# A change to a kernel

A Trainium2 kernel in Tile for eight cores. Each change is traced through the code before it is run; then its result is given, and at the end why.

## The inputs

From the reference program:

~~~python
D_MODEL = 1024
BATCH = 1
SEQ = 2048
DEPTH = 1
CHUNK = 64
N_MIXERS = 4
HEAD_DIM = 64
MIX_WIDTH = D_MODEL
MEM_LEN = 256
X_HEADS = 4
X_WIDTH = X_HEADS * HEAD_DIM
BRANCH_WIDTH = MIX_WIDTH + X_WIDTH
SG_BLOCK = 128
SG_GROUPS = 8
SG_GROUP_CH = MIX_WIDTH // SG_GROUPS
SWA_WINDOW = 128
SWA_Q_HEADS = MIX_WIDTH // HEAD_DIM
SWA_KV_HEADS = 2
SWA_GROUP = SWA_Q_HEADS // SWA_KV_HEADS
WINDOW_CHUNKS = SWA_WINDOW // CHUNK
BAND = (WINDOW_CHUNKS + 1) * CHUNK
REL_BUCKETS = 32
REL_MAX_DIST = 128
CONV_WIDTH = 31
SHORT_CONV_WIDTH = 3
D_FF = -(-8 * D_MODEL // (3 * 256)) * 256
DEEPNORM_ALPHA = (2 * DEPTH) ** 0.25
DEEPNORM_BETA = (8 * DEPTH) ** -0.25
LN_EPS = 1e-5
NEG_INF = -1e30
N_PER_TYPE = tuple(len(range(m, DEPTH, N_MIXERS)) for m in range(N_MIXERS))
kernel_name = 'hybrid_chunk_causal_interleaved_trunk'
_first_inputs = setup_float32
_narrow_inputs = setup_float32
~~~

The reference program's inputs, by name, type and shape, before any split over the cores:

~~~text
x: bfloat16 [1, 2048, 1024]
mem: bfloat16 [1, 256, 1024]
a_w_in: bfloat16 [1, 1024, 2304]
a_v_ln_g: bfloat16 [1, 1024]
a_v_ln_b: bfloat16 [1, 1024]
a_w_s: bfloat16 [1, 8, 128, 128]
a_b_s: bfloat16 [1, 8, 128]
b_w_in: bfloat16 [0, 1024, 1536]
b_sinks: bfloat16 [0, 16]
rel_bias: bfloat16 [32, 16]
c_w_in: bfloat16 [0, 1024, 2304]
c_conv_w: bfloat16 [0, 31, 1024]
c_conv_b: bfloat16 [0, 1024]
c_ln_g: bfloat16 [0, 1024]
c_ln_b: bfloat16 [0, 1024]
d_w_in: bfloat16 [0, 1024, 3328]
d_conv_w: bfloat16 [0, 3, 1024]
w_mem_kv: bfloat16 [1, 1024, 512]
w_o: bfloat16 [1, 1280, 1024]
ln1_g: bfloat16 [1, 1024]
ln1_b: bfloat16 [1, 1024]
ffn_w_in: bfloat16 [1, 1024, 5632]
ffn_w_down: bfloat16 [1, 2816, 1024]
ln2_g: bfloat16 [1, 1024]
ln2_b: bfloat16 [1, 1024]
~~~

## The kernel

This version passes the check below.

~~~python
import concourse.bass as bass
import concourse.tile as tile
from concourse import mybir
from concourse.libnrt import PhysicalAddress, logical_to_physical_core_id
from concourse.masks import make_identity
from concourse.replica_groups import get_dma_mask_from_physical
F32 = mybir.dt.float32
F32R = mybir.dt.float32r
BF16 = mybir.dt.bfloat16
AF = mybir.ActivationFunctionType
OP = mybir.AluOpType
AX = mybir.AxisListType
P = 128
ALPHA = 2.0 ** 0.25
EPS = 1e-5
GROUPS = [list(range(8))]
KT = 8
NF = 22
DFF = 2816
J0 = 6
NWARM = 5
PIECES = [(0, 64), (64, 64), (128, 64), (192, 32), (224, 32)]
def input_shard_spec():
    return {
        "x": (None, ("core_a", "core_b", "hbm"), None),
        "mem": (None, "core_a", None),
        "w_mem_kv": (None, None, ("core_b", "hbm")),
    }
def kernel(tc, ins, outs):
    nc = tc.nc
    out = outs[0]
    x, mem = ins["x"], ins["mem"]
    w_in = ins["a_w_in"][0].rearrange("(k p) n -> p k n", p=P)
    w_kv = ins["w_mem_kv"][0].rearrange("(p k) n -> p k n", p=P)
    w_o = ins["w_o"][0].rearrange("(k p) n -> p k n", p=P)
    w_f = ins["ffn_w_in"][0].rearrange("(k p) n -> p k n", p=P)
    w_d = ins["ffn_w_down"][0].rearrange("(k p) n -> p k n", p=P)
    with (
        tc.tile_pool(name="const", bufs=1) as cp,
        tc.tile_pool(name="act", bufs=1) as ap,
        tc.tile_pool(name="tmp", bufs=2) as tp,
        tc.tile_pool(name="wts", bufs=14) as wp,
        tc.tile_pool(name="mm", bufs=4, space=bass.MemoryType.PSUM) as pp,
        tc.tile_pool(name="acc", bufs=4, space=bass.MemoryType.PSUM) as pacc,
        tc.manual_schedule(),
    ):
        def wslot(name):
            return wp.tile([P, KT, 256], BF16, name=name, tag="w")
        def ps(shape, dt=F32, name="ps"):
            return pp.tile(shape, dt, name=name, tag="mm")
        def pa(shape, dt=F32, name="pa"):
            return pacc.tile(shape, dt, name=name, tag="acc")
        ident = cp.tile([P, P], BF16, name="ident")
        make_identity(nc, ident[:])
        ones = cp.tile([P, 512], BF16, name="ones")
        nc.vector.memset(ones[:], 1.0)
        mhalf = cp.tile([P, 1], F32, name="mhalf")
        nc.vector.memset(mhalf[:], -0.5)
        eps = cp.tile([P, 1], F32, name="eps")
        nc.vector.memset(eps[:], EPS)
        scr = cp.tile([P, 1], F32, name="scr")
        def preload(func):
            nc.scalar.activation(out=scr[:], in_=eps[:], func=func)
        preload(AF.Gelu_apprx_tanh)
        def load_in(c, parts=1):
            w = wslot(f"win{c}")
            n = KT // parts
            for i in range(parts):
                nc.sync.dma_start(out=w[:, i * n:(i + 1) * n, :], in_=w_in[:, i * n:(i + 1) * n, c * 256:(c + 1) * 256])
            return lambda k: w[:, k, :]
        x_sb = [ap.tile([P, 1024], BF16, name=f"x{t}") for t in range(2)]
        mem_sb = ap.tile([P, 1024], BF16, name="mem_sb")
        wkv_sb = ap.tile([P, KT, P], BF16, name="wkv_sb")
        ws_sb = ap.tile([P, 8, P], BF16, name="ws_sb")
        vgb = cp.tile([16, P], BF16, name="vgb")
        l1 = cp.tile([16, P], BF16, name="l1")
        bs_bc = cp.tile([P, 8, P], BF16, name="bs_bc")
        bc = {nm: cp.tile([P, 1024], BF16, name=nm + "_bc") for nm in ("ln1_g", "ln1_b")}
        bp = {(nm, w): cp.tile([P, w], BF16, name=f"{nm}_bp{w}") for nm in ("ln2_g", "ln2_b") for w in (512, 256)}
        def load_bc(nm):
            nc.sync.dma_start(out=bc[nm][:], in_=ins[nm][0:1, :].to_broadcast([P, 1024]))
        win = {}
        for t in range(2):
            nc.sync.dma_start(out=x_sb[t][:], in_=x[0, t * P:(t + 1) * P, :])
        win[4] = load_in(4, 2)
        win[5] = load_in(5, 2)
        nc.sync.dma_start(out=mem_sb[:], in_=mem[0])
        nc.sync.dma_start(out=vgb[0:8, :], in_=ins["a_v_ln_g"][0].rearrange("(g c) -> g c", c=P))
        nc.sync.dma_start(out=vgb[8:16, :], in_=ins["a_v_ln_b"][0].rearrange("(g c) -> g c", c=P))
        nc.sync.dma_start(out=wkv_sb[:], in_=w_kv)
        win[6] = load_in(6, 2)
        win[7] = load_in(7)
        nc.sync.dma_start(out=ws_sb[:], in_=ins["a_w_s"][0].rearrange("g (a r) j -> (g a) r j", r=8))
        warm = ps([P, 512], name="warm")
        for _ in range(NWARM):
            nc.tensor.matmul(warm[:], ones[:, 0:P], ones[:], start=True, stop=True)
        def transpose_rows(src, dst, cols):
            for h in range(2):
                tps = ps([P, 4, P], BF16, name="tps")
                for k in range(4):
                    nc.tensor.transpose(tps[:, k, :], src[:, 4 * h + k, :], ident[:])
                if h == 0:
                    nc.vector.tensor_copy(dst[h][:, :, cols], tps[:])
                else:
                    nc.scalar.copy(dst[h][:, :, cols], tps[:])
        def pair_tile(shape, name):
            return [ap.tile(shape, BF16, name=f"{name}{h}") for h in range(2)]
        def rstd_pool(mv):
            ve = tp.tile([P, 1], F32, name="ve", tag="ve")
            nc.gpsimd.tensor_scalar(out=ve[:], in0=mv[:, 1:2], scalar1=EPS, scalar2=None, op0=OP.add)
            rs = tp.tile([P, 1], F32, name="rs", tag="rs")
            nc.gpsimd.tensor_tensor(out=rs[:], in0=ve[:], in1=mhalf[:], op=OP.pow)
            return rs
        def aggr(st):
            mv = tp.tile([P, 2], F32, name="mv", tag="mv")
            nc.vector.bn_aggr(out=mv[:], in_=st[:].rearrange("p a b -> p (a b)"))
            return mv
        xT = pair_tile([P, 4, 256], "xT")
        z = [ap.tile([P, 1024], F32, name=f"z{t}", tag=f"ze{t}") for t in range(2)]
        def xTs(k, s):
            return xT[k // 4][:, k % 4, s]
        def rows(t):
            return slice(t * P, (t + 1) * P)
        def v_mm(pv, c, t, ks):
            for k in ks:
                nc.tensor.matmul(pv[:], xTs(k, rows(t)), win[4 + c](k), start=(k == 0), stop=(k == KT - 1))
        def v_gelu(pv, c, t):
            nc.scalar.activation(out=z[t][:, c * 256:(c + 1) * 256], in_=pv[:], func=AF.Gelu_apprx_tanh)
        def v_chunk(c, mid=None):
            pvs = [pa([P, 256], name="pv") for _ in range(2)]
            for ks in (range(0, 4), range(4, 8)) if c in (0, 2) else (range(8),):
                for t in range(2):
                    v_mm(pvs[t], c, t, ks)
                    if t == 0 and mid is not None:
                        mid()
            for t in range(2):
                v_gelu(pvs[t], c, t)
        for t in range(2):
            transpose_rows(x_sb[t][:].rearrange("p (k c) -> p k c", k=KT), xT, rows(t))
        v_chunk(0)
        memT = pair_tile([P, 4, P], "memT")
        v_chunk(1, lambda: transpose_rows(mem_sb[:].rearrange("p (c k) -> p k c", k=KT), memT, slice(0, P)))
        win[8] = load_in(8)
        win[0] = load_in(0)
        win[1] = load_in(1)
        nc.sync.dma_start(out=bs_bc[:], in_=ins["a_b_s"][:].rearrange("o g i -> o (g i)").to_broadcast([P, 1024]).rearrange("p (g i) -> p g i", g=8))
        for c in range(2, 4):
            win[c] = load_in(c)
        nc.sync.dma_start(out=l1[0:8, :], in_=ins["ln1_g"][0].rearrange("(g c) -> g c", c=P))
        nc.sync.dma_start(out=l1[8:16, :], in_=ins["ln1_b"][0].rearrange("(g c) -> g c", c=P))
        wo = []
        for c in range(5):
            w = wslot(f"wo{c}")
            v = w[:].rearrange("p a b -> p (a b)").rearrange("p (a b) -> p a b", a=2)
            nc.sync.dma_start(out=v, in_=w_o[:, 2 * c:2 * c + 2, :])
            wo.append(v)
        load_bc("ln1_g")
        load_bc("ln1_b")
        wf = {}
        for c in range(11):
            for half in range(2):
                w = wslot(f"wf{c}_{half}")
                nc.sync.dma_start(out=w[:], in_=w_f[:, :, half * DFF + c * 256: half * DFF + (c + 1) * 256])
                wf[c, half] = w
        wd = []
        for c in range(11):
            w = wslot(f"wd{c}")
            v = w[:].rearrange("p a b -> p (a b)").rearrange("p (a b) -> p a b", a=2)
            nc.sync.dma_start(out=v, in_=w_d[:, 2 * c:2 * c + 2, :])
            wd.append(v)
        for (nm, w), tile_ in bp.items():
            n = P * w // 1024
            for i in range(1024 // w):
                nc.sync.dma_start(out=tile_[n * i:n * i + n, :], in_=ins[nm][0:1, w * i:w * i + w].to_broadcast([n, w]))
        stv = [tp.tile([P, 2, 6], F32, name=f"stv{t}", tag=f"stv{t}") for t in range(2)]
        pkv = ps([P, P], name="pkv")
        for k in range(KT):
            nc.tensor.matmul(pkv[:], wkv_sb[:, k, :], memT[k // 4][:, k % 4, :], start=(k == 0), stop=(k == KT - 1))
        kvT = ap.tile([P, P], F32, name="kvT")
        nc.vector.tensor_copy(kvT[:], pkv[:])
        kvg = ap.tile([P, 8, P], F32, name="kvg")
        with tc.collective(replica_groups=GROUPS, shared_outs=[kvg[:]], sems=1) as cc:
            (recv,) = cc.sems
            inc = cc.remote_dma_broadcast_einops(kvg[:], kvT[:], remote_sem=recv, repeat="R p f -> S p R f")
            cc.wait_inc(recv, inc, acquire=[kvg[:]])
        for t in range(2):
            nc.vector.bn_stats(out=stv[t][:, 0, :], in_=z[t][:, 0:512])
        v_chunk(2)
        v_chunk(3)
        pcol = ps([P, 16], BF16, name="pcol")
        nc.tensor.transpose(pcol[:], vgb[:], ident[0:16, 0:16])
        vcol = cp.tile([P, 16], F32, name="vcol")
        nc.vector.tensor_copy(vcol[:], pcol[:])
        wT = ap.tile([P, 8, P], BF16, name="wT")
        wps = ps([P, 8, P], BF16, name="wps")
        for r in range(8):
            nc.tensor.transpose(wps[:, r, :], ws_sb[:, r, :], ident[:])
        nc.scalar.copy(wT[:].rearrange("j g (a r) -> j (g a) r", r=8), wps[:].rearrange("j r q -> j q r"))
        nc.gpsimd.memset(wT[64:128, :, 0:64], 0.0)
        zn = [ap.tile([P, 1024], BF16, name=f"zn{t}") for t in range(2)]
        mvs, rss = [], []
        for t in range(2):
            nc.vector.bn_stats(out=stv[t][:, 1, :], in_=z[t][:, 512:1024])
            mvs.append(aggr(stv[t]))
            rss.append(rstd_pool(mvs[t]))
        qT = ap.tile([P, 2, 256], F32R, name="qT")
        pq = ps([P, 2, 256], name="pq")
        T = ap.tile([P, 8, P], F32, name="T")
        for j in range(2):
            for k in range(KT):
                nc.tensor.matmul(pq[:, j, :], win[8](k)[:, j * P:(j + 1) * P], xTs(k, slice(0, 256)), start=(k == 0), stop=(k == KT - 1))
            pw = ps([P, 4, P], name="pw")
            nc.tensor.matmul(pw[:], ones[:, 0:P], wT[:, 4 * j:4 * j + 4, :], start=True, stop=True)
            for g in range(4 * j, 4 * j + 4):
                nc.scalar.activation(out=T[:, g, :], in_=pw[:, g % 4, :], func=AF.Identity, scale=vcol[:, 8 + g:9 + g])
        for t in range(2):
            nc.vector.tensor_scalar(out=zn[t][:], in0=z[t][:], scalar1=mvs[t][:, 0:1], scalar2=rss[t][:], op0=OP.subtract, op1=OP.mult)
        nc.vector.tensor_scalar(out=qT[:], in0=pq[:], scalar1=0.125, scalar2=None, op0=OP.mult)
        for hh in range(2):
            gs = slice(4 * hh, 4 * hh + 4)
            nc.gpsimd.tensor_tensor(out=T[:, gs, :], in0=T[:, gs, :], in1=bs_bc[:, gs, :], op=OP.add)
        uT = [ap.tile([P, 2, 256], BF16, name=f"uT{c}") for c in range(4)]
        br = [ap.tile([P, 2, 256], BF16, name=f"br{c}") for c in range(4)]
        bra = [ap.tile([P, 256], BF16, name=f"bra{j}") for j in range(2)]
        def u_mm(c, halves=(0, 1), pu=None):
            if pu is None:
                pu = pa([P, 2, 256], name="pu")
            for s in halves:
                for k in range(KT):
                    nc.tensor.matmul(pu[:, s, :], win[c](k)[:, s * P:(s + 1) * P], xTs(k, slice(0, 256)), start=(k == 0), stop=(k == KT - 1))
            return pu
        def u_gelu(c, pu):
            nc.scalar.activation(out=uT[c][:], in_=pu[:], func=AF.Gelu_apprx_tanh)
        def mix_mm(c):
            psv = ps([P, 2, 256], name="psv")
            for s in range(2):
                g = 2 * c + s
                for t in range(2):
                    nc.tensor.matmul(psv[:, s, rows(t)], zn[t][:, g * P:(g + 1) * P], wT[:, g, :], start=True, stop=True)
            return psv
        def mix_dve(c, psv):
            mt = tp.tile([P, 2, 256], F32, name="mt", tag="mt")
            for s in range(2):
                g = 2 * c + s
                nc.vector.scalar_tensor_tensor(out=mt[:, s, :].rearrange("p (a i) -> p a i", a=2), in0=psv[:, s, :].rearrange("p (a i) -> p a i", a=2), scalar=vcol[:, g:g + 1], in1=T[:, g:g + 1, :].to_broadcast([P, 2, P]), op0=OP.mult, op1=OP.add)
            nc.gpsimd.tensor_tensor(out=br[c][:], in0=mt[:], in1=uT[c][:], op=OP.mult)
        kT = ap.tile([P, 2, 2, P], F32R, name="kT")
        vT = ap.tile([P, 2, 2, P], BF16, name="vT")
        kvg_v = kvg[:].rearrange("p (a c) m -> p c a m", a=2)
        e = [ap.tile([P, 4, 256], F32, name=f"e{t}", tag=f"ze{t}") for t in range(2)]
        p = [[ap.tile([P, 2, 256], BF16, name=f"p{t}{par}", tag=f"pn{t}{par}") for par in range(2)] for t in range(2)]
        sm = [tp.tile([P, 4], F32, name=f"sm{t}", tag=f"sm{t}") for t in range(2)]
        nmx = [tp.tile([P, 4], F32, name=f"nmx{t}", tag=f"nmx{t}") for t in range(2)]
        def scores(t):
            pscs = [ps([P, 2, 256], name="psc") for _ in range(2)]
            for j in range(2):
                for par in range(2):
                    b0 = 64 * par
                    nc.tensor.matmul(pscs[par][:, j, :], qT[b0:b0 + 64, j, rows(t)], kT[b0:b0 + 64, j].rearrange("p a m -> p (a m)"), start=True, stop=True)
            return pscs
        def score_max(t, pscs):
            for par in range(2):
                nc.vector.reduce_max(out=nmx[t][:, 2 * par:2 * par + 2], in_=pscs[par][:], axis=AX.X, negate=True)
        def exps(t, pscs):
            for par in range(2):
                for j in range(2):
                    i = 2 * par + j
                    nc.scalar.activation(out=e[t][:, i, :], in_=pscs[par][:, j, :], func=AF.Exp, bias=nmx[t][:, i:i + 1], accum_out=sm[t][:, i:i + 1])
        def softmax_norm(t):
            ri = tp.tile([P, 4], F32, name="ri", tag="ri")
            nc.vector.reciprocal(out=ri[:], in_=sm[t][:])
            for i in range(4):
                nc.vector.tensor_scalar(out=p[t][i // 2][:, i % 2, :], in0=e[t][:, i, :], scalar1=ri[:, i:i + 1], scalar2=None, op0=OP.mult)
        pT = [ap.tile([P, 2, 2, 256], BF16, name=f"pT{par}") for par in range(2)]
        V = ap.tile([P, 2, 2, P], BF16, name="V")
        def p_transpose(t):
            for par in range(2):
                ptp = ps([P, 2, 2, P], BF16, name="ptp")
                for j in range(2):
                    for mc in range(2):
                        nc.tensor.transpose(ptp[:, j, mc, :], p[t][par][:, j, mc * P:(mc + 1) * P], ident[:])
                if par == 0:
                    nc.vector.tensor_copy(pT[par][:, :, :, rows(t)], ptp[:])
                else:
                    nc.scalar.copy(pT[par][:, :, :, rows(t)], ptp[:])
        def attn_out(j):
            pat = ps([P, 256], name="pat")
            for mc in range(2):
                for par in range(2):
                    nc.tensor.matmul(pat[64 * par:64 * par + 64, :], V[:, mc, j, 64 * par:64 * par + 64], pT[par][:, j, mc, :], start=(mc == 0), stop=(mc == 1))
            if j == 0:
                nc.vector.tensor_copy(bra[j][:], pat[:])
            else:
                nc.scalar.copy(bra[j][:], pat[:])
        pus = {}
        pus[0] = u_mm(0)
        u_gelu(0, pus[0])
        for c in range(2):
            psv = mix_mm(c)
            if c == 0:
                mix_dve(0, psv)
        pus[1] = u_mm(1)
        u_gelu(1, pus[1])
        preload(AF.Exp)
        mix_dve(1, psv)
        nc.vector.tensor_copy(kT[:], kvg_v[:, 0:2])
        scs = [scores(t) for t in range(2)]
        for t in range(2):
            score_max(t, scs[t])
            exps(t, scs[t])
        pus[2] = u_mm(2)
        nc.vector.tensor_copy(vT[:], kvg_v[:, 2:4])
        softmax_norm(0)
        u_gelu(2, pus[2])
        pus[3] = u_mm(3)
        u_gelu(3, pus[3])
        preload(AF.Silu)
        pvt = ps([P, 2, 2, P], BF16, name="pvt")
        for j in range(2):
            for a in range(2):
                nc.tensor.transpose(pvt[:, a, j, :], vT[:, j, a, :], ident[:])
        nc.vector.tensor_copy(V[:], pvt[:])
        mix_dve(2, mix_mm(2))
        softmax_norm(1)
        mix_dve(3, mix_mm(3))
        ya = [[None, None], [None, None]]
        KORD = list(range(10))
        def wo_mm(t, hh, ks):
            if ya[t][hh] is None:
                ya[t][hh] = pa([P, 512], name=f"ya{t}{hh}")
            for kt in ks:
                l = br[kt // 2][:, kt % 2, rows(t)] if kt < 8 else bra[kt - 8][:, rows(t)]
                nc.tensor.matmul(ya[t][hh][:], l, wo[kt // 2][:, kt % 2, hh * 512:(hh + 1) * 512], start=(kt == KORD[0]), stop=(kt == KORD[-1]))
        wo_mm(0, 0, KORD[:4])
        p_transpose(0)
        p_transpose(1)
        wo_mm(0, 1, KORD[:4])
        attn_out(0)
        attn_out(1)
        pcol2 = ps([P, 16], BF16, name="pcol2")
        nc.tensor.transpose(pcol2[:], l1[:], ident[0:16, 0:16])
        l1col = cp.tile([P, 16], F32, name="l1col")
        nc.vector.tensor_copy(l1col[:], pcol2[:])
        x1T = pair_tile([P, 4, 256], "x1T")
        n1 = [[ap.tile([P, 512], BF16, name=f"n1_{t}{hh}", tag=f"pn{t}{hh}") for hh in range(2)] for t in range(2)]
        r2 = [ap.tile([P, 1024], F32, name=f"r2_{t}", tag=f"ze{t}") for t in range(2)]
        def ytile(hh):
            return tp.tile([P, 512], F32, name="y", tag=f"y{hh}")
        st1 = [tp.tile([P, 2, 6], F32, name=f"st1_{t}", tag=f"st1_{t}") for t in range(2)]
        y1 = [[ytile(hh) for hh in range(2)] for t in range(2)]
        ln1mv = [None, None]
        def halves(hh):
            return slice(hh * 512, (hh + 1) * 512)
        def ln1_half(t, hh):
            nc.vector.scalar_tensor_tensor(out=y1[t][hh][:], in0=x_sb[t][:, halves(hh)], scalar=ALPHA, in1=ya[t][hh][:], op0=OP.mult, op1=OP.add)
            nc.vector.bn_stats(out=st1[t][:, hh, :], in_=y1[t][hh][:])
            if hh == 1:
                mv = aggr(st1[t])
                ln1mv[t] = (mv, rstd_pool(mv))
        def ln1_apply(t):
            mv, rs = ln1mv[t]
            for hh in range(2):
                nc.vector.tensor_scalar(out=n1[t][hh][:], in0=y1[t][hh][:], scalar1=mv[:, 0:1], scalar2=rs[:], op0=OP.subtract, op1=OP.mult)
        def x1_transpose(t, hhs=(0, 1)):
            for hh in hhs:
                tps = ps([P, 4, P], BF16, name="tps1")
                for k in range(4):
                    nc.tensor.transpose(tps[:, k, :], n1[t][hh][:, k * P:(k + 1) * P], ident[:])
                for k in range(4):
                    o_ = x1T[hh][:, k, rows(t)]
                    kk = 4 * hh + k
                    if hh == 0:
                        nc.vector.tensor_scalar(out=o_, in0=tps[:, k, :], scalar1=l1col[:, kk:kk + 1], scalar2=l1col[:, 8 + kk:9 + kk], op0=OP.mult, op1=OP.add)
                    else:
                        nc.scalar.activation(out=o_, in_=tps[:, k, :], func=AF.Identity, scale=l1col[:, kk:kk + 1], bias=l1col[:, 8 + kk:9 + kk])
        def residual(t):
            for hh in range(2):
                nc.gpsimd.tensor_tensor(out=r2[t][:, halves(hh)], in0=n1[t][hh][:], in1=bc["ln1_g"][:, halves(hh)], op=OP.mult)
            nc.gpsimd.tensor_tensor(out=r2[t][:], in0=r2[t][:], in1=bc["ln1_b"][:], op=OP.add)
        hT = ap.tile([P, NF, 256], BF16, name="hT")
        FK = [0, 4, 1, 5, 2, 6, 3, 7]
        def ffn_in(f, c0, n):
            c, s = f // 2, f % 2
            pf = ps([P, 2, n], name="pf")
            for half in range(2):
                for k in FK:
                    nc.tensor.matmul(pf[:, half, :], wf[c, half][:, k, s * P:(s + 1) * P], x1T[k // 4][:, k % 4, c0:c0 + n], start=(k == FK[0]), stop=(k == FK[-1]))
            sl = tp.tile([P, n], F32, name="sl", tag="sl")
            nc.scalar.activation(out=sl[:], in_=pf[:, 0, :], func=AF.Silu)
            nc.vector.tensor_tensor(out=hT[:, f, c0:c0 + n], in0=sl[:], in1=pf[:, 1, :], op=OP.mult)
        wo_mm(0, 0, KORD[4:])
        ln1_half(0, 0)
        wo_mm(0, 1, KORD[4:])
        ln1_half(0, 1)
        wo_mm(1, 0, KORD)
        wo_mm(1, 1, KORD[:4])
        ln1_apply(0)
        x1_transpose(0, (0,))
        ln1_half(1, 0)
        wo_mm(1, 1, KORD[4:6])
        x1_transpose(0, (1,))
        wo_mm(1, 1, KORD[6:])
        ln1_half(1, 1)
        ffn_in(0, 0, P)
        ffn_in(1, 0, P)
        ln1_apply(1)
        ffn_in(2, 0, P)
        ffn_in(3, 0, P)
        x1_transpose(1)
        for f in range(4, J0):
            ffn_in(f, 0, P)
        residual(0)
        residual(1)
        def width(j):
            return 1024 * PIECES[j][1] // P
        r2p = [ap.tile([P, width(j)], F32, name=f"r2p{j}") for j in range(len(PIECES))]
        def move_residual(j):
            r0, n = PIECES[j]
            w = width(j)
            for i in range(P // n):
                nc.scalar.dma_start(out=r2p[j][n * i:n * i + n, :], in_=r2[r0 // P][r0 % P:r0 % P + n, w * i:w * i + w])
        for f in range(J0):
            ffn_in(f, P, P)
        for f in range(J0, NF):
            ffn_in(f, 0, 256)
            if 10 <= f < 10 + len(PIECES):
                move_residual(f - 10)
        preload(AF.Sqrt)
        ev = [ap.tile([P, 8, width(j)], BF16, name=f"ev{j}") for j in range(len(PIECES))]
        def out_view(j, i):
            r0, n = PIECES[j]
            w = width(j)
            return out[0].rearrange("(r q) d -> q r d", r=8)[r0:r0 + n, :, w * i:w * i + w]
        def rstd_act(mv):
            sd = tp.tile([P, 1], F32, name="sd", tag="sd")
            nc.scalar.activation(out=sd[:], in_=mv[:, 1:2], func=AF.Sqrt, bias=eps[:])
            rs = tp.tile([P, 1], F32, name="rs2", tag="rs2")
            nc.vector.reciprocal(out=rs[:], in_=sd[:])
            return rs
        def down_piece(j):
            r0, n = PIECES[j]
            w = width(j)
            nt = P // n
            yd = pa([P, w], name="yd")
            for f in range(NF):
                for i in range(nt):
                    nc.tensor.matmul(yd[n * i:n * i + n, :], hT[:, f, r0:r0 + n], wd[f // 2][:, f % 2, w * i:w * i + w], start=(f == 0), stop=(f == NF - 1))
            y = tp.tile([P, w], F32, name="yp", tag="yp")
            nc.vector.scalar_tensor_tensor(out=y[:], in0=r2p[j][:], scalar=ALPHA, in1=yd[:], op0=OP.mult, op1=OP.add)
            sx = tp.tile([P, nt, 6], F32, name="sx", tag=f"sx{nt}")
            nc.vector.bn_stats(out=sx[:, 0, :], in_=y[:])
            for i in range(2):
                nc.vector.tensor_copy(sx[64 * i:64 * i + 64, 1, :], sx[64 - 64 * i:P - 64 * i, 0, :])
            if nt == 4:
                for i in range(4):
                    o_ = 32 * (i ^ 1)
                    nc.vector.tensor_copy(sx[32 * i:32 * i + 32, 2:4, :], sx[o_:o_ + 32, 0:2, :])
            mv = aggr(sx)
            nc.vector.scalar_tensor_tensor(out=y[:], in0=y[:], scalar=mv[:, 0:1], in1=bp["ln2_g", w][:], op0=OP.subtract, op1=OP.mult)
            rs = rstd_act(mv)
            nc.vector.scalar_tensor_tensor(out=ev[j][:, 0, :], in0=y[:], scalar=rs[:], in1=bp["ln2_b", w][:], op0=OP.mult, op1=OP.add)
        with tc.collective(replica_groups=GROUPS, shared_outs=[b[:] for b in ev], sems=len(PIECES)) as cc:
            for j in range(len(PIECES)):
                down_piece(j)
            for arm in tc.SwitchCoreId([mybir.EngineType.Pool, mybir.EngineType.SP], n=256):
                r = arm.logical % 8
                base = arm.logical - r
                dst = PhysicalAddress.from_phys(logical_to_physical_core_id(base, arm.node_id_4), node_id=arm.node_id_4)
                if r == 0:
                    n = 0
                    for q in range(1, 8):
                        src = logical_to_physical_core_id(base + q, arm.node_id_4)
                        n += get_dma_mask_from_physical(src, dst.phys).bit_count()
                    cc.wait_entry_barrier(synchronizes=[])
                    for j, (r0, nr) in enumerate(PIECES):
                        cc.wait_inc(cc.sems[j], n, acquire=[ev[j][:]])
                        for i in range(P // nr):
                            nc.sync.dma_start(out=out_view(j, i), in_=ev[j][nr * i:nr * i + nr])
                else:
                    for j in range(len(PIECES)):
                        cc.remote_dma(ev[j][:, r, :], ev[j][:, 0, :], remote_sem=cc.sems[j], pid=dst.pnc, routing_id=dst.rid,
                                      dma_engine_mask=get_dma_mask_from_physical(arm.pa.phys, dst.phys))
~~~

## The check

Each version is built for the chip and then run in the instruction-level simulator with its race detector on. The run must end, and the outputs must be finite and agree with the reference within bounds. A version can fail by a data race, a semaphore race, a deadlock, NaN or inf, wrong values, a read of memory that it has not written, or a refusal by the build. The simulator fills memory that was never written with NaN and refuses most reads of bytes that still belong to an earlier tile. Tile gives a tile its slot at its first write; tiles of one tag take their slots in the order in which the code first writes them, while other ready work may be reordered; a deadlock over slots is found when the kernel is built. The race detector takes semaphore waits and drains, with what follows from them, as order. Queue order serves between TensorE's matmuls and transposes, except in the row-tile case below; on another engine it does not order a compute instruction's write after an earlier compute instruction's read, whatever the distance. It also counts as data races, when nothing orders them, two engines on one PSUM bank and 32-partition quadrant, reads included; two matmuls from different row tiles of one tiling mode into one bank and quadrant; and two Pool instructions in which different Q7 cores both read or both write the same 16 partitions, the cores being counted from each operand's start partition. A wait on an engine's compute instruction covers its earlier compute instructions. Most reads of SBUF or PSUM bytes last written under another tensor's name are refused, padding included.

## Change 1, to the kernel above

~~~diff
--- before.py
+++ after.py
@@ -58,6 +58,8 @@
         nc.vector.memset(mhalf[:], -0.5)
         eps = cp.tile([P, 1], F32, name="eps")
         nc.vector.memset(eps[:], EPS)
+        ident_a = cp.tile([P, P], F32R, name="ident_a")
+        nc.vector.tensor_scalar(out=ident_a[:], in0=ident[:], scalar1=ALPHA, scalar2=None, op0=OP.mult)
         scr = cp.tile([P, 1], F32, name="scr")
         def preload(func):
             nc.scalar.activation(out=scr[:], in_=eps[:], func=func)
@@ -209,6 +211,7 @@
         for j in range(2):
             for k in range(KT):
                 nc.tensor.matmul(pq[:, j, :], win[8](k)[:, j * P:(j + 1) * P], xTs(k, slice(0, 256)), start=(k == 0), stop=(k == KT - 1))
+        for j in range(2):
             pw = ps([P, 4, P], name="pw")
             nc.tensor.matmul(pw[:], ones[:, 0:P], wT[:, 4 * j:4 * j + 4, :], start=True, stop=True)
             for g in range(4 * j, 4 * j + 4):
@@ -271,23 +274,25 @@
             nc.vector.reciprocal(out=ri[:], in_=sm[t][:])
             for i in range(4):
                 nc.vector.tensor_scalar(out=p[t][i // 2][:, i % 2, :], in0=e[t][:, i, :], scalar1=ri[:, i:i + 1], scalar2=None, op0=OP.mult)
-        pT = [ap.tile([P, 2, 2, 256], BF16, name=f"pT{par}") for par in range(2)]
+        pT = [ap.tile([P, 2, 2, 2, P], BF16, name=f"pT{t}") for t in range(2)]
         V = ap.tile([P, 2, 2, P], BF16, name="V")
         def p_transpose(t):
+            ptp = ps([P, 2, 2, 2, P], BF16, name="ptp")
             for par in range(2):
-                ptp = ps([P, 2, 2, P], BF16, name="ptp")
                 for j in range(2):
                     for mc in range(2):
-                        nc.tensor.transpose(ptp[:, j, mc, :], p[t][par][:, j, mc * P:(mc + 1) * P], ident[:])
-                if par == 0:
-                    nc.vector.tensor_copy(pT[par][:, :, :, rows(t)], ptp[:])
-                else:
-                    nc.scalar.copy(pT[par][:, :, :, rows(t)], ptp[:])
+                        nc.tensor.transpose(ptp[:, par, j, mc, :], p[t][par][:, j, mc * P:(mc + 1) * P], ident[:])
+            o_ = pT[t][:]
+            if t == 0:
+                nc.scalar.copy(o_, ptp[:])
+            else:
+                nc.vector.tensor_copy(o_, ptp[:])
         def attn_out(j):
             pat = ps([P, 256], name="pat")
-            for mc in range(2):
-                for par in range(2):
-                    nc.tensor.matmul(pat[64 * par:64 * par + 64, :], V[:, mc, j, 64 * par:64 * par + 64], pT[par][:, j, mc, :], start=(mc == 0), stop=(mc == 1))
+            for t in range(2):
+                for mc in range(2):
+                    for par in range(2):
+                        nc.tensor.matmul(pat[64 * par:64 * par + 64, rows(t)], V[:, mc, j, 64 * par:64 * par + 64], pT[t][:, par, j, mc, :], start=(mc == 0), stop=(mc == 1))
             if j == 0:
                 nc.vector.tensor_copy(bra[j][:], pat[:])
             else:
@@ -295,6 +300,7 @@
         pus = {}
         pus[0] = u_mm(0)
         u_gelu(0, pus[0])
+        nc.scalar.copy(kT[:], kvg_v[:, 0:2])
         for c in range(2):
             psv = mix_mm(c)
             if c == 0:
@@ -303,28 +309,27 @@
         u_gelu(1, pus[1])
         preload(AF.Exp)
         mix_dve(1, psv)
-        nc.vector.tensor_copy(kT[:], kvg_v[:, 0:2])
         scs = [scores(t) for t in range(2)]
         for t in range(2):
             score_max(t, scs[t])
             exps(t, scs[t])
         pus[2] = u_mm(2)
-        nc.vector.tensor_copy(vT[:], kvg_v[:, 2:4])
+        nc.gpsimd.tensor_copy(vT[:], kvg_v[:, 2:4])
         softmax_norm(0)
         u_gelu(2, pus[2])
         pus[3] = u_mm(3)
         u_gelu(3, pus[3])
-        preload(AF.Silu)
         pvt = ps([P, 2, 2, P], BF16, name="pvt")
         for j in range(2):
             for a in range(2):
                 nc.tensor.transpose(pvt[:, a, j, :], vT[:, j, a, :], ident[:])
         nc.vector.tensor_copy(V[:], pvt[:])
-        mix_dve(2, mix_mm(2))
         softmax_norm(1)
-        mix_dve(3, mix_mm(3))
+        psv2 = mix_mm(2)
+        psv3 = mix_mm(3)
+        mix_dve(2, psv2)
         ya = [[None, None], [None, None]]
-        KORD = list(range(10))
+        KORD = [0, 1, 2, 3, 8, 9, 4, 5, 6, 7]
         def wo_mm(t, hh, ks):
             if ya[t][hh] is None:
                 ya[t][hh] = pa([P, 512], name=f"ya{t}{hh}")
@@ -334,6 +339,8 @@
         wo_mm(0, 0, KORD[:4])
         p_transpose(0)
         p_transpose(1)
+        mix_dve(3, psv3)
+        preload(AF.Silu)
         wo_mm(0, 1, KORD[:4])
         attn_out(0)
         attn_out(1)
@@ -343,7 +350,7 @@
         nc.vector.tensor_copy(l1col[:], pcol2[:])
         x1T = pair_tile([P, 4, 256], "x1T")
         n1 = [[ap.tile([P, 512], BF16, name=f"n1_{t}{hh}", tag=f"pn{t}{hh}") for hh in range(2)] for t in range(2)]
-        r2 = [ap.tile([P, 1024], F32, name=f"r2_{t}", tag=f"ze{t}") for t in range(2)]
+        r2 = [ap.tile([P, 1024], F32 if t == 0 else F32R, name=f"r2_{t}", tag=f"ze{t}") for t in range(2)]
         def ytile(hh):
             return tp.tile([P, 512], F32, name="y", tag=f"y{hh}")
         st1 = [tp.tile([P, 2, 6], F32, name=f"st1_{t}", tag=f"st1_{t}") for t in range(2)]
@@ -413,7 +420,7 @@
         residual(1)
         def width(j):
             return 1024 * PIECES[j][1] // P
-        r2p = [ap.tile([P, width(j)], F32, name=f"r2p{j}") for j in range(len(PIECES))]
+        r2p = [ap.tile([P, width(j)], F32 if j < 2 else F32R, name=f"r2p{j}") for j in range(3)]
         def move_residual(j):
             r0, n = PIECES[j]
             w = width(j)
@@ -423,7 +430,7 @@
             ffn_in(f, P, P)
         for f in range(J0, NF):
             ffn_in(f, 0, 256)
-            if 10 <= f < 10 + len(PIECES):
+            if 10 <= f < 13:
                 move_residual(f - 10)
         preload(AF.Sqrt)
         ev = [ap.tile([P, 8, width(j)], BF16, name=f"ev{j}") for j in range(len(PIECES))]
@@ -442,13 +449,18 @@
             w = width(j)
             nt = P // n
             yd = pa([P, w], name="yd")
+            if j > 2:
+                for i in range(nt):
+                    nc.tensor.matmul(yd[n * i:n * i + n, :], ident_a[:, r0 - P:r0 - P + n], r2[1][:, w * i:w * i + w], start=True, stop=False)
             for f in range(NF):
                 for i in range(nt):
-                    nc.tensor.matmul(yd[n * i:n * i + n, :], hT[:, f, r0:r0 + n], wd[f // 2][:, f % 2, w * i:w * i + w], start=(f == 0), stop=(f == NF - 1))
+                    nc.tensor.matmul(yd[n * i:n * i + n, :], hT[:, f, r0:r0 + n], wd[f // 2][:, f % 2, w * i:w * i + w], start=(f == 0 and j <= 2), stop=(f == NF - 1))
             y = tp.tile([P, w], F32, name="yp", tag="yp")
-            nc.vector.scalar_tensor_tensor(out=y[:], in0=r2p[j][:], scalar=ALPHA, in1=yd[:], op0=OP.mult, op1=OP.add)
+            if j <= 2:
+                nc.vector.scalar_tensor_tensor(out=y[:], in0=r2p[j][:], scalar=ALPHA, in1=yd[:], op0=OP.mult, op1=OP.add)
+            src = y if j <= 2 else yd
             sx = tp.tile([P, nt, 6], F32, name="sx", tag=f"sx{nt}")
-            nc.vector.bn_stats(out=sx[:, 0, :], in_=y[:])
+            nc.vector.bn_stats(out=sx[:, 0, :], in_=src[:])
             for i in range(2):
                 nc.vector.tensor_copy(sx[64 * i:64 * i + 64, 1, :], sx[64 - 64 * i:P - 64 * i, 0, :])
             if nt == 4:
@@ -456,7 +468,7 @@
                     o_ = 32 * (i ^ 1)
                     nc.vector.tensor_copy(sx[32 * i:32 * i + 32, 2:4, :], sx[o_:o_ + 32, 0:2, :])
             mv = aggr(sx)
-            nc.vector.scalar_tensor_tensor(out=y[:], in0=y[:], scalar=mv[:, 0:1], in1=bp["ln2_g", w][:], op0=OP.subtract, op1=OP.mult)
+            nc.vector.scalar_tensor_tensor(out=y[:], in0=src[:], scalar=mv[:, 0:1], in1=bp["ln2_g", w][:], op0=OP.subtract, op1=OP.mult)
             rs = rstd_act(mv)
             nc.vector.scalar_tensor_tensor(out=ev[j][:, 0, :], in0=y[:], scalar=rs[:], in1=bp["ln2_b", w][:], op0=OP.mult, op1=OP.add)
         with tc.collective(replica_groups=GROUPS, shared_outs=[b[:] for b in ev], sems=len(PIECES)) as cc:
~~~

### Trace

1. The hunks in order.
- `ident_a`: new const [P, P] F32R, 512 B per partition, written by VectorE from BF16 `ident`.
- The `pw`/`T` part leaves the `pq` loop; tag "mm".
- `pT` is now per row tile, [P,2,2,2,P] BF16; `ptp` is one tile per t; `attn_out` writes `pat` in column halves.
- The `kT` copy goes to ScalarE, earlier; the `vT` copy goes to Pool.
- `preload(AF.Silu)` moves later; `mix_mm(2)` and `mix_mm(3)` are issued together, and `mix_dve(3)` comes after the p transposes.
- `KORD` is permuted.
- `r2[1]` and `r2p[2]` become F32R; only three `r2p` tiles and three moves remain.
- `down_piece` for j = 3, 4 adds the residual with an F32R matmul, then reads `yd` straight from PSUM.

2. `ident_a`: is its source ready? `make_identity(nc, ident[:])` and the new `tensor_scalar` are dependency-tracked. Every element is written, under its own name. Space: plus 512 B, minus two `r2p` tiles of 256*4 = 1024 B each, so the total falls.

3. Could the split of the `pw` loop exhaust "mm"? Four slots: `pcol`, `wps`, `pq`, `pw0`, then `pw1` takes the slot of `pcol`, freed by the `vcol` copy. `pq` is held until `qT`. Its bank holds two groups in turn: j = 1's start clears bits after j = 0 is complete, and the data stay. No cycle.

4. `ptp` is 2*2*2*128*2 B = 2048 B, one bank exactly. The transposes at [par, j, mc] write 128 even, aligned elements each. For t = 0 ScalarE copies everything, for t = 1 VectorE does, in different banks. The copy has four free dims, all contiguous on both sides, a shape that collapses to one run.

5. `attn_out(0)`: at t = 0, mc = 0, par = 0 the output is `pat[0:64, 0:128]` with start, then par 1 writes `pat[64:128, 0:128]`, in other quadrants; mc = 1 adds. At t = 1 start clears the same banks' bits, but columns 0:128 are already finished and are only read later. Does a partial sum get lost? No: both mc values of t = 0 precede it on TensorE, whose matmuls stay in program order. All operands use K = 128, so there is one row tile. `pT[t][:, par, j, mc, :]` is [m, row], matching `V[:, mc, j, ...]` by m. The values agree with the old layout.

6. `nc.scalar.copy(kT[:], kvg_v[:, 0:2])` reads `kvg` after `cc.wait_inc(recv, inc, acquire=[kvg[:]])`. Could ScalarE waiting there close a cycle across cores? The sends need `kvT`, which comes from `pkv` and `memT`, all issued before. `memT[1]` is a ScalarE copy, but an earlier one. No cycle. F32R output on ScalarE goes to SBUF and fills `kT` completely before `scores`.

7. `nc.gpsimd.tensor_copy(vT[:], kvg_v[:, 2:4])`: both operands are in SBUF, start at partition 0 and so use the same Q7 cores as the neighbouring Pool work. The reader is `nc.tensor.transpose(pvt...)`, a tracked cross-engine dependency.

8. Slots of "mm" around the mix: four score tiles, then `pvt`, `psv2`, `psv3`, `ptp0`, `ptp1`. `ptp1` needs `pvt`'s slot, freed by the `V` copy issued earlier on VectorE. `mix_dve(3)` stands behind the t = 1 copy on VectorE, which needs only `ptp1`. The next tiles, `pat` for j = 0 and `pat` for j = 1, take slots freed by instructions already issued. `mt` has two buffers and is consumed by Pool. No deadlock.

9. `KORD = [0,1,2,3,8,9,4,5,6,7]`: the first four use `br[0]`, `br[1]`; the rest are 8, 9, 4..7. Start is kt = 0, stop is kt = 7, each index once. For (1,1) the slices [:4], [4:6], [6:] are 0..3, 8, 9, 4..7. `br[3]` is written in the code before kt = 6 reads it. Complete.

10. `r2[1]` is F32R and keeps tag "ze1" and 4096 B. Pool writes all of it. `move_residual(2)` moves rows 0:64 of `r2[1]` into `r2p[2]`, F32R to F32R, so no DMA cast. f = 10, 11, 12 give j = 0, 1, 2. `r2p[j]` is used only for j <= 2.

11. `down_piece(3)`: r0 = 192, n = 32, w = 256, nt = 4. `ident_a[:, 64:96]` against `r2[1][:, 256*i:256*i+256]` gives ALPHA times rows 64..95, the right value. `down_piece(4)` uses 96:128, also right. Starts are per quadrant: i = 0..3 clear partitions 0-31, 32-63, 64-95, 96-127, and no later start disturbs them, since `start=(f == 0 and j <= 2)` is False. Logically the sum is right.

12. Is that matmul a legal form? Its output is `yd[n * i:n * i + n, :]`, starting at partition 32 for i = 1, so the instruction must sit on column tile 32 with M = 32. The Trainium skill's page on PSUM states that float32r matmuls force col_grp = 0xf, the whole-array column mask, and that the output's first partition is also the column tile position and the lowest quadrant of col_grp. With a mask of 0xf the lowest quadrant is 0, while the output starts at 32, 64 or 96. The TensorE page adds that a tile position which differs from the output's start partition is refused.

13. Does passing code close this? The only other F32R matmuls are those in `scores`: `qT[b0:b0 + 64, ...]` gives row position 64, but their output is `pscs[par][:, j, :]`, partitions 0..127, column position 0. The `yd` and `pat` column tiles are BF16. So no printed line shows F32R on a column tile other than 0. The BF16 matmuls that follow in the group are ordinary. The exact check of the builder is not printed, so this remains an inference from the forced mask.

14. The readers of `yd`: `bn_stats(in_=src[:])`, then `scalar_tensor_tensor` with `in0=src[:]` from PSUM and `in1=bp[...]` from SBUF, a single PSUM tensor input. `y` is written whole before `ev` reads it. `yd` keeps its "acc" slot, one of four, until then. TensorE fills another bank for the next piece. Sound.

15. Weighing: races, slots, values and collective order all close. The riskiest access is the F32R matmul into partitions 32, 64 and 96 of `yd`; column mask and output start disagree there on every schedule, and this would be met when the kernel is built. If the float32r form accepts a 32-column tile after all, nothing else found stops a pass. The forecast is a build refusal, with moderate confidence.

Verdict before the run: the build refuses it (chance of passing: 45 in 100).

### Result

The version was refused by the build.

~~~text
ValueError: only gpsimd can initiate dmas that cast (dtypes that differ, or float32r to float32r), but attempted to cast in_=AP(tensor=Tile(name='r2_1_721', shape=VecI64([128, 1024]), dtype=dt.float32r, base_partition=0, manual_sbuf_range=None, manual_base_name=None, donated_from=None), offset=0, ap=[[1024, 64], [1, 512]], const_val=None, runtime_checks=(), dep_tracking_offset=None) to out=AP(tensor=Tile(name='r2p2_951', shape=VecI64([128, 512]), dtype=dt.float32r, base_partition=0, manual_sbuf_range=None, manual_base_name=None, donated_from=None), offset=0, ap=[[512, 64], [1, 512]], const_val=None, runtime_checks=(), dep_tracking_offset=None)
~~~

## Trying a fix

The message refuses a DMA from `r2_1_721`, float32r, offset 0, 64 rows of pitch 1024 and 512 elements, into `r2p2_951`, also float32r. That is `move_residual(2)`: `PIECES[2]` is (128, 64), so `w` is 512 and the first copy, i = 0, takes `r2[1][0:64, 0:512]`. The message counts float32r to float32r as a cast, which only Pool may issue, while `move_residual` issues from `nc.scalar`. The change set it off by giving `r2[1]` and `r2p[2]` dtype F32R; equal dtypes do not help, so step 10 errs. The float32r source is wanted by the residual matmuls, so this repair gives this one transfer a permitted issuer. Moves 0 and 1 stay F32 on ScalarE. No other printed DMA touches a float32r tile.

~~~diff
--- before.py
+++ after.py
@@ -426,5 +426,6 @@
             w = width(j)
             for i in range(P // n):
-                nc.scalar.dma_start(out=r2p[j][n * i:n * i + n, :], in_=r2[r0 // P][r0 % P:r0 % P + n, w * i:w * i + w])
+                eng = nc.gpsimd if j == 2 else nc.scalar
+                eng.dma_start(out=r2p[j][n * i:n * i + n, :], in_=r2[r0 // P][r0 % P:r0 % P + n, w * i:w * i + w])
         for f in range(J0):
             ffn_in(f, P, P)
~~~

Both copies of `move_residual(2)` now come from Pool, the issuer that the message allows for float32r. Their source is finished by Pool's `residual(1)`, their reader is the tracked VectorE instruction of `down_piece(2)`, and no space or slot count changes. The refusal came before any `down_piece` was traced, so it may have hidden one at the float32r matmuls into partitions 32, 64 and 96 of `yd`. That second fault is the main risk. Chance of passing: 60 in 100.

The patched version was refused by the build.

~~~text
(Matmult: I-1585)Source Kernel "test_kernel:timed_kernel"File "kernel.py",line 455 [INTERNAL_ERROR] [NCC_IXCG864] ISA check failed - Please open a support ticket at https:/issues/new. You may also be able to obtain more information using the 'XLA_IR_DEBUG' and 'XLA_HLO_DEBUG' environment variables.
~~~

### A second try, on top of the first

The first refusal is gone; one that it hid now shows, the risk that steps 12 and 13 named. By the hunk headers and the line added since, line 455 is the `ident_a` matmul into `yd[n * i:n * i + n, :]`. Its 32 outputs start at partition 0, 32, 64 or 96. By the Trainium skill's PSUM page a float32r matmul forces the full column mask; likely the ISA check rejects it on a 32-column tile. The message, I-1585, names no operand. The passing float32r matmuls, in `scores`, write partitions 0 to 127. This repair does so too, yet puts rows r0 - 128 onward of column block i only into partitions 32i to 32i + 31: 32 scaled identity columns between zeros, windowed at 96 - 32i, with start only at i = 0. That keeps float32r, where BF16 would round the residual.

~~~diff
--- before.py
+++ after.py
@@ -59,6 +59,8 @@
         eps = cp.tile([P, 1], F32, name="eps")
         nc.vector.memset(eps[:], EPS)
-        ident_a = cp.tile([P, P], F32R, name="ident_a")
-        nc.vector.tensor_scalar(out=ident_a[:], in0=ident[:], scalar1=ALPHA, scalar2=None, op0=OP.mult)
+        ident_a = cp.tile([P, 2, 224], F32R, name="ident_a")
+        for q in range(2):
+            for c0, m, i0, a in ((0, 96, 0, 0.0), (96, 32, 64 + 32 * q, ALPHA), (128, 96, 0, 0.0)):
+                nc.vector.tensor_scalar(out=ident_a[:, q, c0:c0 + m], in0=ident[:, i0:i0 + m], scalar1=a, scalar2=None, op0=OP.mult)
         scr = cp.tile([P, 1], F32, name="scr")
         def preload(func):
@@ -453,5 +455,5 @@
             if j > 2:
                 for i in range(nt):
-                    nc.tensor.matmul(yd[n * i:n * i + n, :], ident_a[:, r0 - P:r0 - P + n], r2[1][:, w * i:w * i + w], start=True, stop=False)
+                    nc.tensor.matmul(yd[:], ident_a[:, j - 3, 96 - n * i:224 - n * i], r2[1][:, w * i:w * i + w], start=(i == 0), stop=False)
             for f in range(NF):
                 for i in range(nt):
~~~

Each float32r matmul now has 128 output partitions from partition 0, as in `scores`. Four of them sum, three adding zero per block, so `yd` holds ALPHA times the residual before the BF16 matmuls add in each quadrant. `ident_a` grows from 512 to 1792 bytes, below the 2048 that the two dropped `r2p` tiles free. Left are a different ISA objection, the Pool cast DMA at a later stage and a race never yet run; these outweigh little. Chance of passing: 77 in 100.

The patched version passed the check.

The passing run confirms both patches together, but not the second alone, and it was not run on a chip. It cures the two refusals and keeps every part of the change. The price is 1792 bytes per partition for `ident_a` instead of 512, and outputs over all 128 partitions with zeros added outside the wanted block. That the column tile made the ISA check fail remains a guess; the message gives no reason.

## Why change 1 failed

The rule behind the first refusal is in the message and on the Trainium skill's page on DMA: a float32r source is read as float32, so a float32r destination always casts, and a cast during DMA belongs to the software descriptor path, issued from gpsimd. Equal dtypes do not avoid it. Before the change `r2` and `r2p` were F32 on both sides, so `nc.scalar` could issue every move.

The second refusal is an ISA check on the new `ident_a` matmul. The passing run bears out a form that the check accepts: float32r with 128 outputs from partition 0, each block placed by a window over zeros. It does not show which term of the refused form broke the check. The forced column mask of step 12 is the likely one. The original kernel had no float32r matmul with an output narrower than 128 partitions.

On a chip. The build refuses this version, so no program exists and nothing reaches a chip.

The trace in hindsight. The verdict of a build refusal was right, but the first refusal was not the one that the trace forecast.

Step 10, "F32R to F32R, so no DMA cast": false; a float32r destination always casts, and the queue is ScalarE's.

Steps 12 and 15 pointed at the float32r matmul into `yd`, and the build did refuse it once the DMA was mended. The reason they give, mask 0xf against the output start, remains an inference, as step 13 concedes.

Step 15, "nothing else found stops a pass": the DMA does.

The patched version also settles the doubts over slots and values.

To carry over. When a change turns a tile into float32r for a matmul, list every DMA that touches it. A DMA into a float32r destination counts as a cast even from a float32r source, so one issued from `nc.scalar` or `nc.sync` is refused. Then compare the new float32r matmul's output partitions with those of one that already builds.
